# A change to a kernel

A Trainium2 kernel in raw Bass. Each change is traced through the code before it is run; then its result is given, and at the end why.

## The inputs

From the reference program:

~~~python
D_MODEL = 1024
BATCH = 1
SEQ = 1024
DEPTH = 1
CHUNK = 64
RET_HEADS = 8
RET_DQK = 64
RET_DV = 128
SB_HEADS = 8
SB_DH = 64
SB_BLOCK = 128
D_FF = 4 * D_MODEL
ROPE_BASE = 10000.0
EPS = 1e-6
RET_QK = RET_HEADS * RET_DQK
RET_V = RET_HEADS * RET_DV
SB_W = SB_HEADS * SB_DH
IN_SPLITS = (RET_QK, RET_QK, RET_V, RET_V, SB_W, SB_W, SB_W, D_MODEL, D_MODEL)
D_IN = 2 * RET_QK + 2 * RET_V + 3 * SB_W + 2 * D_MODEL
kernel_name = "hybrid_retention_stickbreaking_block"
_drawn_inputs = setup_inputs
def setup_inputs(seed: int = 0) -> dict:
    key = jax.random.key(seed)
    ks = jax.random.split(key, 18)
    nrm = jax.random.normal
    f32 = jnp.float32
    x = nrm(ks[0], (BATCH, SEQ, D_MODEL), f32)
    c = nrm(ks[1], (BATCH, D_MODEL), f32)
    offset = jax.random.randint(ks[2], (BATCH, 1), 0, 256, dtype=jnp.int32) * CHUNK
    positions = (offset + jnp.arange(SEQ, dtype=jnp.int32)[None, :]).astype(jnp.int32)
    ada_w = nrm(ks[3], (DEPTH, D_MODEL, 6 * D_MODEL), f32) * D_MODEL ** -0.5
    ada_b = 0.01 * nrm(ks[4], (DEPTH, 6 * D_MODEL), f32)
    pre_mix_g = 1.0 + 0.02 * nrm(ks[5], (DEPTH, D_MODEL), f32)
    post_mix_g = 1.0 + 0.02 * nrm(ks[6], (DEPTH, D_MODEL), f32)
    pre_ffn_g = 1.0 + 0.02 * nrm(ks[7], (DEPTH, D_MODEL), f32)
    post_ffn_g = 1.0 + 0.02 * nrm(ks[8], (DEPTH, D_MODEL), f32)
    w_in = nrm(ks[9], (DEPTH, D_MODEL, D_IN), f32) * D_MODEL ** -0.5
    ret_gn_g = 1.0 + 0.02 * nrm(ks[10], (DEPTH, RET_V), f32)
    w_ret_branch = nrm(ks[11], (DEPTH, RET_V, D_MODEL), f32) * RET_V ** -0.5
    w_sb_branch = nrm(ks[12], (DEPTH, SB_W, D_MODEL), f32) * SB_W ** -0.5
    w_out = nrm(ks[13], (DEPTH, D_MODEL, D_MODEL), f32) * D_MODEL ** -0.5
    w_ff1 = nrm(ks[14], (DEPTH, D_MODEL, D_FF), f32) * D_MODEL ** -0.5
    w_ff2 = nrm(ks[15], (DEPTH, D_FF, D_MODEL), f32) * D_FF ** -0.5
    return {"x": x, "c": c, "positions": positions, "ada_w": ada_w, "ada_b": ada_b,
            "pre_mix_g": pre_mix_g, "post_mix_g": post_mix_g, "pre_ffn_g": pre_ffn_g,
            "post_ffn_g": post_ffn_g, "w_in": w_in, "ret_gn_g": ret_gn_g,
            "w_ret_branch": w_ret_branch, "w_sb_branch": w_sb_branch, "w_out": w_out,
            "w_ff1": w_ff1, "w_ff2": w_ff2}
def setup_inputs(seed=0):
    import zlib
    import numpy as np
    out = dict(_drawn_inputs(seed))
    spreads = {}
    factors = {'ada_b': 3.199,
     'pre_mix_g': 3.441,
     'post_mix_g': 4.805,
     'pre_ffn_g': 53.121,
     'post_ffn_g': 81.11,
     'ret_gn_g': 60.729}
    for name, (base, spread) in spreads.items():
        noise = np.random.default_rng([zlib.crc32(name.encode()), seed]).standard_normal(out[name].shape)
        drawn = base * np.exp(spread * noise) if base else spread * noise
        out[name] = __import__('jax').numpy.asarray(drawn.astype(out[name].dtype))
    for name, factor in factors.items():
        out[name] = (out[name] * factor).astype(out[name].dtype)
    return out
~~~

## The kernel

This version passes the check below. Parts that the changes do not touch are left out, as marked.

~~~python
import math
from contextlib import ExitStack
import numpy as np
import concourse.bass as bass
from concourse import mybir
P = 128
D = 1024
S = 1024
T = S // P
KC = D // P
HALF = 512
CHUNK = 64
RET_HEADS, RET_DK, RET_DV = 8, 64, 128
SB_HEADS, SB_DH = 8, 64
D_FF = 4 * D
EPS = 1e-6
IN_SPLITS = (512, 512, 1024, 1024, 512, 512, 512, D, D)
PIECE = 2048
RAW = PIECE // 2
STICK_G, STICK_TILES = 2, 16
GATE_G, GATE_TILES = 2, 16
RET_G, RET_TILES = 4, 20
# ... lines 23 to 30 left out
PC_FF = PC_OUT + OUT_G
PIECES = PC_FF + 4 * FF_G
TL_STICK = 1
TL_GATE = TL_STICK + STICK_G * STICK_TILES
TL_RET = TL_GATE + GATE_G * GATE_TILES
# ... lines 36 to 38 left out
EA_STICK = 16
EA_GATE = EA_STICK + 16 * STICK_G
EA_RET = EA_GATE + 8 * GATE_G
EA_MERGE = EA_RET + 8 * RET_G
EA_OUT = EA_MERGE + 4 * MERGE_G
EA_FF = EA_OUT + OUT_TILES * OUT_G
EV_GATE = 0
EV_RET = EV_GATE + 8 * GATE_G
EV_MERGE = EV_RET + 12 * RET_G
EV_FF = EV_MERGE + 4 * MERGE_G
ADA_V = 8
RAW_STICK = 0
RAW_STICK_IT = 6 + 2 * ADA_V
RAW_GATE = RAW_STICK + STICK_G * RAW_STICK_IT
RAW_RET = RAW_GATE + 6 * GATE_G
RAW_MERGE = RAW_RET + 6 * RET_G
RAW_OUT = RAW_MERGE + 4 * MERGE_G
RAW_FF = RAW_OUT + 2 * OUT_G
# ... lines 57 to 62 stand in the diff
    def __init__(self, eng, sem):
        self.eng, self.sem, self.n, self.add = eng, sem, 0, None
    def __call__(self, instruction):
        self.n += 1
        instruction.then_inc(self.sem, 1)
        self.eng.wait_ge(self.sem, self.n if self.add is None else self.add + self.n)
    def enter(self, it, per):
        self.add, self.first, self.per = it * per, self.n, per
# ... lines 71 to 77 stand in the diff
    ctx = ExitStack()
    with ctx:
        def sem(name):
            return ctx.enter_context(nc.semaphore(name))
        def sb(name, shape, dt, c=ctx):
            return c.enter_context(nc.sbuf_tensor(name, shape, dt))
        w_hi = sb("w_hi", [P, 2, PIECE], f32r)
        w_lo = sb("w_lo", [P, 2, PIECE], f32r)
        raw = sb("raw", [P, 2, RAW], f32)
        id_f = sb("id_f", [P, P], f32)
# ... lines 88 to 91 left out
        ones = sb("ones", [P, 1], f32)
# ... lines 93 to 95 left out
        with ExitStack() as c:
            a_hi = sb("a_hi", [P, KC, S], f32r, c)
            a_lo = sb("a_lo", [P, KC, S], f32r, c)
# ... lines 99 to 108 left out
        with ExitStack() as c:
# ... lines 110 to 116 left out
            msk_f = sb("msk_f", [P, P], f32, c)
            scale1 = sb("scale1", [P, KC], f32, c)
            shift1 = sb("shift1", [P, KC], f32, c)
        with ExitStack() as c:
# ... lines 121 to 135 stand in the diff
            with ExitStack() as c2:
                m1s = sb("m1s", [P, KC, S], f32, c2)
        with ExitStack() as c:
            r_hi = sb("r_hi", [P, KC, S], f32r, c)
            r_lo = sb("r_lo", [P, KC, S], f32r, c)
            with ExitStack() as c2:
                qk = sb("qk", [P, T, 256], f32, c2)
# ... lines 143 to 161 left out
        ps = ctx.enter_context(nc.psum_tensor("ps", [P, 8, HALF], f32))
        pg = ps[:, 0:4, :]
        px = ps[:, 4:8, :]
        o_banks = ps[:, 3:5, 0:RET_DV]
        s_banks = ps[:, 5:7, 0:P]
        kv_bank = ps[:, 7, 0:2 * RET_DV]
# ... lines 168 to 173 stand in the diff
        w_split = sem("w_split")
        gemm_done = sem("gemm_done")
        ev_act, ev_dve = sem("ev_act"), sem("ev_dve")
        ada_sum = sem("ada_sum")
        ada_acc = sem("ada_acc")
        ada_mm, ada_ev, mods_out = sem("ada_mm"), sem("ada_ev"), sem("mods_out")
        act_own, dve_own = sem("act_own"), sem("dve_own")
# ... lines 181 to 186 stand in the diff
        m1_out, m1_in, cols_in, cols_ready = sem("m1_out"), sem("m1_in"), sem("cols_in"), sem("cols_ready")
        dp_in, rot_done, qk_tr, qkT_ready = [sem("dp_in0"), sem("dp_in1")], sem("rot_done"), sem("qk_tr"), sem("qkT_ready")
        kdec_done, s_done, st_ready, kv_done = sem("kdec_done"), sem("s_done"), sem("st_ready"), sem("kv_done")
        state_done, o_done, o_copied = sem("state_done"), sem("o_done"), sem("o_copied")
        rvar_ready, rroot_done, rnorm_done = sem("rvar_ready"), sem("rroot_done"), sem("rnorm_done")
# ... lines 192 to 203 left out
        def _(sp):
            def load(src, slot, after):
                if after is not None:
                    sp.wait_ge(*after)
                sp.dma_start(raw[:, slot, :], src).then_inc(raw_full[slot], 16)
# ... lines 209 to 216 left out
            sp.dma_start(xs[:, 4:8, :], xv[:, 4:8, :]).then_inc(x_in1, 16)
            for n in range(ADA_V):
                sp.dma_start(ada_s[:, 2 * n:2 * n + 2, :],
                             ada[2 * n:2 * n + 2, :, :].rearrange("k p n -> p k n")).then_inc(ada_in[n], 16)
            load(wstream[2, :, :], 0, (w_split, 2))
            load(wstream[3, :, :], 1, (w_split, 4))
# ... lines 223 to 241 stand in the diff
                         (w_split, 4 * n + 2 * slot - 2))
            ov = out.rearrange("(t p) d -> p t d", p=P)
            for t in range(T):
                sp.wait_ge(fin_ready, t + 1)
                sp.dma_start(ov[:, t, :], y[:, t, :]).then_inc(out_done, 16)
            sp.wait_ge(out_done, 16 * T)
        @block.gpsimd
        def _(pool):
            def piece(n, use, slot, free):
                if free is not None:
                    pool.wait_ge(gemm_done, free)
                for h in range(2):
                    part = slice(h * RAW, (h + 1) * RAW)
                    pool.wait_ge(raw_full[h], 16 * use)
                    nc.gpsimd.tensor_tensor(w_hi[:, slot, part], raw[:, h, :], zero[:, 0:1].broadcast_to([P, RAW]), ALU.add).then_inc(w_split, 1)
                    pool.wait_ge(w_split, 4 * n + 2 * h + 1)
                    nc.gpsimd.tensor_tensor(w_lo[:, slot, part], raw[:, h, :], w_hi[:, slot, part].bitcast(f32),
# ... lines 259 to 269 stand in the diff
                    piece(PC_RET + 6 * g + j, RAW_RET // 2 + 6 * g + j + 1, slot,
                          TL_RET + 2 * RET_TILES * g + free)
            with pool.Fori(0, MERGE_G) as g:
                for j, slot, free in ((0, 0, -4), (1, 1, 0)):
# ... lines 274 to 282 left out
        def _(pe):
            def tile(outp, lhs, rhs, chunks, sem=gemm_done):
                for k in range(chunks):
# ... lines 286 to 288 left out
                    last = nc.tensor.matmul(outp, ll, rh, start=False, stop=(k == chunks - 1))
                last.then_inc(sem, 1)
            def piece_T(n, slot, xh, xl, free, banks=pg, chunks=KC, cols=256, order=TT, sem=gemm_done):
                pe.wait_ge(w_split, 4 * n + 4)
                for j, (m, th) in enumerate(order):
                    if free(j) is not None:
                        pe.wait_ge(*free(j))
                    tile(banks[:, j % 4, :],
                         lambda k: tuple(w[:, slot, k * cols + m * P:k * cols + (m + 1) * P] for w in (w_hi, w_lo)),
                         lambda k: (xh[:, k, th * HALF:(th + 1) * HALF], xl[:, k, th * HALF:(th + 1) * HALF]),
                         chunks, sem)
            def piece_N(n, slot, xh, xl, free, chunks=KC, cols=256, after=None, tiles=range(T)):
                pe.wait_ge(w_split, 4 * n + 4)
                for t in tiles:
                    if free(t) is not None:
                        pe.wait_ge(*free(t))
                    tile(pg[:, t % 4, 0:cols],
                         lambda k: (xh[:, k, t * P:(t + 1) * P], xl[:, k, t * P:(t + 1) * P]),
                         lambda k: tuple(w[:, slot, k * cols:(k + 1) * cols] for w in (w_hi, w_lo)),
                         chunks)
                    if after:
                        after(t)
            pe.sem_inc(gemm_done, 1)
            pe.wait_ge(smalls_in, 64)
            def x_transposed(u):
                th, c = divmod(u, KC)
                pe.wait_ge(n1_x, 4 * (th + 1))
                bank, left = norm_bank(u)
                if left:
                    pe.wait_ge(ev_act, left)
                for q in range(4):
                    last = nc.tensor.transpose(bank[:, q * P:(q + 1) * P],
                                               xs[:, 4 * th + q, c * P:(c + 1) * P], id_f[:, :])
                last.then_inc(n1_tr, 1)
            for u in range(7):
                x_transposed(u)
# ... lines 325 to 391 stand in the diff
                piece_T(n, g % 2, a_hi, a_lo, lambda j: (ev_dve, ev - 3 + j) if g else None)
                piece_T(n + 1, 1 - g % 2, a_hi, a_lo, lambda j: (ev_act, ea + j + 1))
                piece_T(n + 2, g % 2, sbt_hi, sbt_lo, lambda j: (ev_act, ea + j + 5) if j < 4 else (ev_dve, ev + j - 3),
                        chunks=4, cols=HALF, order=tuple((m, th) for m in range(4) for th in range(2)))
            def ret_group(g, sub, it):
                ea, ev = EA_RET + 8 * g, EV_RET + 12 * g
                n = PC_RET + 3 * g
                def qk_transposed(i):
# ... lines 400 to 402 left out
                    for m in range(2):
                        last = nc.tensor.transpose(px[:, i % 2, m * P:(m + 1) * P], qk[:, i, m * P:(m + 1) * P], id_f[:, :])
# ... lines 405 to 408 left out
                def scores(i):
                    pe.wait_ge(qkT_ready, 8 * g + (8 if i == 0 else i + 1))
                    for h in range(2):
                        last = nc.tensor.matmul(s_banks[:, h, :], qkT[64 * h:64 * h + 64, i, P:2 * P],
                                                qkT[64 * h:64 * h + 64, i, 0:P], start=True, stop=True)
                    last.then_inc(s_done, 1)
# ... lines 415 to 517 left out
        def _(act):
# ... lines 519 to 533 left out
            for u in range(16):
                c = u % KC
                act.wait_ge(n1_tr, u + 1)
                if u >= 2:
                    act.wait_ge(n1_split, 2 * (u - 1))
                nc.scalar.activation(hf[:, u % 2, :], norm_bank(u)[0], ACT.Identity, bias=shift1[:, c:c + 1],
# ... lines 540 to 574 stand in the diff
            for g in range(GATE_G):
                for j in range(8):
                    m, th = TT[j % 4]
                    act.wait_ge(gemm_done, TL_GATE + GATE_TILES * g + j + 1)
                    nc.scalar.activation(m1s[:, 4 * g + 2 * (j // 4) + m, th * HALF:(th + 1) * HALF],
                                         pg[:, j % 4, :], ACT.Sigmoid).then_inc(ev_act, 1)
            act.wait_ge(ev_dve, 8 * GATE_G)
            act.dma_start(m1_dram[:, :, :], m1s[:, :, :]).then_inc(m1_out, 16)
            def ret_group(g, sub):
                act.dma_start(dp[:, sub, :, :], dprime[ds(g, 1), :, :, :].rearrange("a p h n -> (a p) h n")).then_inc(dp_in[sub], 16)
                tl = TL_RET + RET_TILES * g
# ... lines 586 to 698 left out
        def _(dve):
            own = Steps(dve, dve_own)
            V = nc.vector
            dve.sem_inc(gl_mm, 2)
            dve.sem_inc(ff_lo, 2)
# ... lines 704 to 711 stand in the diff
            own(V.tensor_copy(pos_f[:, :], pos_i[:, :]))
# ... lines 713 to 726 stand in the diff
                own(V.reciprocal(tiny[:, 24 + a:28 + a], tiny[:, 16 + a:20 + a]))
                for i in range(a, a + 4):
                    V.tensor_scalar(xs[:, i, :], xs[:, i, :], tiny[:, 24 + i:25 + i], None, ALU.mult).then_inc(n1_x, 1)
            norm_x(0)
            for i in range(T):
                last = V.tensor_scalar(ang[:, i, :], sm[:, C_FREQ:C_FREQ + 32], pos_f[:, i:i + 1], None, ALU.mult)
# ... lines 733 to 737 left out
            for bits in (6, 15, 24, 40):
                part = math.floor(rest * 2.0 ** bits) / 2.0 ** bits if bits < 40 else float(np.float32(rest))
                rest -= part
                own(V.scalar_tensor_tensor(ang[:, :, :], angk[:, :, :], -part, ang[:, :, :], ALU.mult, ALU.add))
            pi = float(np.nextafter(np.float32(math.pi), np.float32(0)))
            V.tensor_scalar(ang[:, :, :], ang[:, :, :], pi, -pi, ALU.min, ALU.max).then_inc(ang_ready, 1)
            dve.wait_ge(ang_ready, 1)
            V.scalar_tensor_tensor(angk[:, :, :], ang[:, :, :], -1.0, ang[:, :, :], ALU.mult, ALU.max).then_inc(ang_ready, 1)
# ... lines 746 to 752 stand in the diff
                    V.tensor_scalar(sums, ada_s[:, n, :], silu_c[:, 0:1], None, ALU.mult).then_inc(ada_sum, 1)
                else:
                    dve.wait_ge(ada_sum, n)
                    V.scalar_tensor_tensor(sums, ada_s[:, n, :], silu_c[:, k:k + 1], sums, ALU.mult, ALU.add).then_inc(ada_sum, 1)
            dve.wait_ge(ada_mm, 2)
            own(V.tensor_tensor(scale1[:, :], px[:, 3, 0:KC], sm[:, C_ADAB + 8:C_ADAB + 16], ALU.add))
            V.scalar_tensor_tensor(scale1[:, :], scale1[:, :], 1.0, sm[:, C_PREMIX:C_PREMIX + KC], ALU.add, ALU.mult).then_inc(ada_ev, 1)
            V.tensor_tensor(shift1[:, :], px[:, 3, KC:2 * KC], sm[:, C_ADAB:C_ADAB + 8], ALU.add).then_inc(ada_ev, 1)
            for u in range(16):
                th, c = divmod(u, KC)
                cols = slice(th * HALF, (th + 1) * HALF)
                dve.wait_ge(ev_act, u + 1)
# ... lines 765 to 811 stand in the diff
            V.tensor_tensor(shift2[:, :], shift2[:, :], sm[:, C_ADAB + 24:C_ADAB + 32], ALU.add).then_inc(cols_ready, 1)
            for g in range(GATE_G):
                for j in range(8):
                    m, th = divmod(j, 2)
                    dst = m1s[:, 4 * g + m, th * HALF:(th + 1) * HALF]
# ... lines 817 to 819 left out
            def ret_group(g, sub, it):
                tl, ev = TL_RET + RET_TILES * g, EV_RET + 12 * g
                def psum4(i):
                    return pg[:, i % 4, 0:256].rearrange("p (a h d) -> p a h d", a=4, h=2)
                for i in range(T):
                    dve.wait_ge(gemm_done, tl + i + 1)
                    dst = qk[:, i, :].rearrange("p (a h d) -> p a h d", a=4, h=2)
# ... lines 827 to 894 left out
                def low(u):
                    th, h = divmod(u, 2)
                    cols = slice(th * HALF, (th + 1) * HALF)
                    dve.wait_ge(r_hi_done, 4 * g + u + 1)
                    hi, lo = (t[:, ds(2 * g + h, 1), cols].rearrange("p a n -> p (a n)") for t in (r_hi, r_lo))
                    V.tensor_tensor(lo, wide[:, u % 2, :], hi.bitcast(f32), ALU.subtract).then_inc(r_lo_done, 1)
# ... lines 901 to 988 left out
            def ff_group(g):
# ... lines 990 to 994 left out
                for j in range(16):
                    d, t = divmod(j, 8)
                    dst = y[:, t, d * HALF:(d + 1) * HALF]
# ... lines 998 to 1006 left out
def weight_pieces(w_in, w_ret, w_sb, w_out, w_ff1, w_ff2):
    at = dict(zip(("qr", "kr", "vr", "gr", "qs", "ks", "vs", "ar", "as"), np.cumsum((0,) + IN_SPLITS[:-1])))
    def tall(w, *cols):
        block = np.concatenate([w[:, a:a + n] for a, n in cols], axis=1)
        return block.reshape(KC, P, 256).transpose(1, 0, 2).reshape(P, PIECE)
    def flat(w, row, col):
# ... lines 1013 to 1019 stand in the diff
        ps += [tall(w_in, (at["qr"] + 128 * g, 128), (at["kr"] + 128 * g, 128)),
               tall(w_in, (at["vr"] + 256 * g, 256)), tall(w_in, (at["gr"] + 256 * g, 256))]
    for g in range(MERGE_G):
        ps += [tall(w_in, (at["ar"] + 256 * g, 256)), tall(w_ret, (256 * g, 256))]
# ... lines 1024 to 1043 left out
def kernel(x, c, positions, ada_w, ada_b, pre_mix_g, post_mix_g, pre_ffn_g, post_ffn_g,
# ... lines 1045 to 1047 left out
    A = lambda a: np.asarray(a)
    cols = lambda v: np.asarray(v).reshape(-1, P).T
# ... lines 1050 to 1052 left out
    smalls = np.concatenate([cols(A(c)[0]), cols(A(pre_mix_g)[0]), cols(A(pre_ffn_g)[0])] + [cols(ab[v]) for v in range(6)]
                            + [cols(A(ret_gn_g)[0]), kdec, row2, row, chunk, freq], axis=1)
    aw = A(ada_w)[0].reshape(KC, P, 6, D).transpose(2, 0, 1, 3)
    n = np.arange(P)
# ... lines 1057 to 1063 stand in the diff
        "maskd": np.where(n[None, :] < n[:, None], 0.0, -1e30).astype(np.float32),
        "dprime": dp,
        "adab": ab,
        "postg": np.stack([A(post_mix_g)[0], A(post_ffn_g)[0]]),
# ... lines 1068 to 1077 left out
~~~

## The check

Each version is built for the chip and then run in the instruction-level simulator with its race detector on. The run must end, and the outputs must be finite and agree with the reference within bounds. A version can fail by a data race, a semaphore race, a deadlock, NaN or inf, wrong values, a read of memory that it has not written, or a refusal by the build. The simulator fills memory that was never written with NaN and refuses most reads of bytes that still belong to an earlier tile.

## Change 1, to the kernel above

~~~diff
--- before.py
+++ after.py
@@ -57,6 +57,10 @@
 C_C, C_PREMIX, C_PREFFN, C_ADAB, C_GN = 0, 8, 16, 24, 72
 C_KDEC, C_ROW2, C_ROW, C_CHUNK, C_FREQ, C_END = 80, 88, 96, 104, 108, 140
 MIX = [(c, slice(0, S)) for c in range(6)] + [(c, slice(th * HALF, (th + 1) * HALF)) for th in range(2) for c in (6, 7)]
+STICK_TILE = ([("q", 0, 0), ("k", 0, 1)] + [("v", t, (2 + t) % 4) for t in range(4)] +
+              [("q", 1, 1), ("k", 1, 3)] + [("v", t, 1 + 2 * (t % 2)) for t in range(4, 8)] +
+              [("q", 0, 0), ("k", 0, 1), ("q", 1, 1), ("k", 1, 3)])
+STICK_BESIDE = ({1: 6, 3: 7, 4: 8, 5: 9, 6: 10, 7: 11}, {3: 14, 7: 15})
 ADA_ORDER = (1, 0, 2, 4, 3, 5)
 TT = ((0, 0), (1, 0), (0, 1), (1, 1))
 class Steps:
@@ -71,7 +75,7 @@
     def leave(self, turns):
         assert self.n - self.first == self.per, (self.n - self.first, self.per)
         self.n, self.add = self.first + turns * self.per, None
-def build_block(nc, x, wstream, ada, smalls, pos, ident, maskd, dprime, adab, postg, out, m1_dram, mods, x2_dram):
+def build_block(nc, x, wstream, ada, ada_rows, smalls, pos, ident, maskd, dprime, adab, postg, out, m1_dram, mods, x2_dram):
     f32, f32r, bf16, i32 = mybir.dt.float32, mybir.dt.float32r, mybir.dt.bfloat16, mybir.dt.int32
     ALU, ACT = mybir.AluOpType, mybir.ActivationFunctionType
     ds = bass.ds
@@ -121,15 +125,14 @@
             sbt_hi = sb("sbt_hi", [P, 4, S], f32r, c)
             sbt_lo = sb("sbt_lo", [P, 4, S], f32r, c)
             with ExitStack() as c2:
-                qT = sb("qT", [P, 2, S], f32, c2)
-                kT = sb("kT", [P, 2, S], f32, c2)
+                qk_hi = sb("qk_hi", [P, 2, S], f32r, c2)
+                qk_lo = sb("qk_lo", [P, 2, S], f32r, c2)
                 vs = sb("vs", [P, T, 256], f32, c2)
+                aT = sb("aT", [P, 2, S], f32, c2)
                 sg = sb("sg", [P, 2, S], f32, c2)
-                pr = sb("pr", [P, 2, S + 8], f32, c2)
-                uu = sb("uu", [P, S], f32, c2)
-                aT = sb("aT", [P, 2, S], f32, c2)
-                on = sb("on", [P, 256], f32, c2)
-                acc = sb("acc", [P, D], f32, c2)
+                uu = sb("uu", [P, 2, S + 8], f32, c2)
+                on = sb("on", [P, P], f32, c2)
+                acc = sb("acc", [P, HALF], f32, c2)
                 silu_c = sb("silu_c", [P, KC], f32, c2)
                 id_b = sb("id_b", [P, P], bf16, c2)
                 msk_b = sb("msk_b", [P, P], bf16, c2)
@@ -168,6 +171,9 @@
         def norm_bank(u):
             bank = u if u < 7 else 0 if u == 7 else 2 + (u - 8) % 5
             return ps[:, bank, :], 0 if u < 7 else 1 if u == 7 else u - 5 if u < 13 else u - 4
+        def at_bank(u):
+            first = u % 2 if u < 8 else 0
+            return px[:, first:2, :].rearrange("p a n -> p (a n)")
         smalls_in, x_in0, x_in1, c_ready = sem("smalls_in"), sem("x_in0"), sem("x_in1"), sem("c_ready")
         raw_full = [sem("raw_full0"), sem("raw_full1")]
         zero_set = sem("zero_set")
@@ -181,6 +187,7 @@
         ang_ready, trig_done = sem("ang_ready"), sem("trig_done")
         n1_root, n1_x, n1_tr, n1_split = sem("n1_root"), sem("n1_x"), sem("n1_tr"), sem("n1_split")
         ada_in = [sem(f"ada_in{n}") for n in range(ADA_V)]
+        qk_low, ada_half = sem("qk_low"), sem("ada_half")
         z_done, sg_done, scan_done, a_done = sem("z_done"), sem("sg_done"), sem("scan_done"), sem("a_done")
         at_tr, at_ready, av_done = sem("at_tr"), sem("at_ready"), sem("av_done")
         on_ready, on_tr, sbt_ready = sem("on_ready"), sem("on_tr"), sem("sbt_ready")
@@ -223,19 +230,29 @@
             with sp.Fori(0, STICK_G) as g:
                 def weight(j, after):
                     load(wstream[ds(6 * g + j, 1), :, :].rearrange("a p n -> (a p) n"), j % 2, after)
-                for j in (4, 5):
-                    weight(j, (w_split, 12 * g + 2 * j - 2))
-                for v in range(2):
-                    for k in range(ADA_V):
-                        n = ADA_V * v + k
-                        src = ada[ds(2 * ADA_V * (g + 1) + n, 1), :, :].rearrange("a p n -> (a p) n")
-                        after = (w_split, 12 * g + 10 + 2 * n) if n < 2 else (ada_acc, 2 * ADA_V * g + n - 1)
-                        load(src, n % 2, after)
-                    if v == 1:
-                        for j in range(6, 10):
-                            weight(j, (ada_acc, 2 * ADA_V * g + 2 * ADA_V - 7 + j) if j < 8 else (w_split, 12 * g + 2 * j - 2))
-                    sp.wait_ge(ada_ev, 4 * g + 2 * v + 2 + 2)
-                    sp.dma_start(mods[ds(2 * g + v, 1), :], acc[0:1, :]).then_inc(mods_out, 16)
+                def ada_half_in(m, after):
+                    load(ada_rows[ds(16 * g + m, 1), :, :].rearrange("a p n -> (a p) n"), m % 2, after)
+                def row_out(sub, hv):
+                    sp.wait_ge(ada_ev, 2 + 4 * g + 2 * sub + hv + 1)
+                    sp.dma_start(mods[ds(2 * g + sub, 1), hv * HALF:(hv + 1) * HALF], acc[0:1, :]).then_inc(mods_out, 16)
+                for m in range(16):
+                    sub, n = divmod(m, 8)
+                    if m == 8:
+                        for j in (4, 5):
+                            weight(j, (ada_acc, 16 * g + 3 + j))
+                    if m == 12:
+                        for j in (6, 7):
+                            weight(j, (ada_acc, 16 * g + 5 + j))
+                    after = {0: (w_split, 12 * g + 6), 1: (w_split, 12 * g + 8), 8: (w_split, 12 * g + 10), 9: (w_split, 12 * g + 12),
+                             12: (w_split, 12 * g + 14), 13: (w_split, 12 * g + 16)}.get(m, (ada_acc, 16 * g + m - 1))
+                    ada_half_in(m, after)
+                    if n == 5:
+                        row_out(sub, 0)
+                    if m == 9:
+                        row_out(0, 1)
+                for j in (8, 9):
+                    weight(j, (ada_acc, 16 * g + 7 + j))
+                row_out(1, 1)
             with sp.Fori(PC_GATE + 2, PIECES) as n:
                 for slot in range(2):
                     load(wstream[ds(2 * n + slot, 1), :, :].rearrange("a p n -> (a p) n"), slot,
@@ -259,11 +276,12 @@
                                             ALU.subtract).then_inc(w_split, 1)
             nc.gpsimd.memset(zero[:, :], 0.0).then_inc(zero_set, 1)
             pool.wait_ge(zero_set, 1)
+            piece(0, 1, 0, TL_STICK)
+            piece(1, 2, 1, TL_STICK)
             with pool.Fori(0, STICK_G) as g:
-                for j, slot, free in ((0, 0, 0), (1, 1, 0), (2, 0, 4)):
-                    piece(3 * g + j, RAW_STICK // 2 + (RAW_STICK_IT // 2) * g + j + 1, slot,
-                          TL_STICK + STICK_TILES * g + free)
-            for j, free in enumerate((0, 0, 4, 8, 16, 20)):
+                for j, use, slot, free in ((2, 7, 0, 8), (3, 10, 0, 16), (4, 13, 1, 12)):
+                    piece(3 * g + j, (RAW_STICK_IT // 2) * g + use, slot, TL_STICK + STICK_TILES * g + free)
+            for j, free in ((2, 4), (3, 8), (4, 16), (5, 20)):
                 piece(PC_GATE + j, RAW_GATE // 2 + j + 1, j % 2, TL_GATE + free)
             with pool.Fori(0, RET_G // 2) as g:
                 for j, slot, free in ((0, 0, 0), (1, 1, 0), (2, 0, 8), (3, 1, 16), (4, 0, 20), (5, 1, 28)):
@@ -325,67 +343,119 @@
             for v in range(2):
                 pe.wait_ge(ada_sum, ADA_V * (v + 1))
                 for c in range(KC):
-                    last = nc.tensor.matmul(px[:, 3, v * KC + c:v * KC + c + 1], (acc, uu)[v][:, c * P:(c + 1) * P],
+                    last = nc.tensor.matmul(px[:, 3, v * KC + c:v * KC + c + 1], sg[:, v, c * P:(c + 1) * P],
                                             ones[:, 0:1], start=True, stop=True)
                 last.then_inc(ada_mm, 1)
             for u in range(7, 16):
                 x_transposed(u)
+            def passes(outp, hi, lo, r_hi_, r_lo_, start, stop):
+                nc.tensor.matmul(outp, hi, r_hi_, start=start, stop=False)
+                nc.tensor.matmul(outp, hi, r_lo_, start=False, stop=False)
+                return nc.tensor.matmul(outp, lo, r_hi_, start=False, stop=stop)
+            def stick_pair(g, sub):
+                G, base = 2 * g + sub, 32 * g + 16 * sub
+                def scores(s):
+                    i, h = divmod(s, 2)
+                    if s == 8:
+                        pe.wait_ge(qk_low, 8 * g + 4 * sub + 4)
+                        if sub == 0:
+                            pe.wait_ge(ev_act, EA_STICK + 16 * g + 12)
+                    w, rows_ = (i + 1) * P, slice(64 * h, 64 * h + 64)
+                    if s >= 2:
+                        pe.wait_ge(sg_done, 2 * base + 2 * (s - 1))
+                    for o in range(0, w, HALF):
+                        n = min(HALF, w - o)
+                        bank = pg[:, 2 * h + o // HALF, :]
+                        passes(bank[:, 0:n], *(t[rows_, 0, i * P:(i + 1) * P] for t in (qk_hi, qk_lo)),
+                               *(t[rows_, 1, o:o + n] for t in (qk_hi, qk_lo)), True, o + n < w)
+                    nc.tensor.matmul(bank[:, n - P:n], id_b[:, :], msk_b[:, :], start=False, stop=True).then_inc(z_done, 1)
+                def weights_transposed(u):
+                    i, first = u // 2, (u % 2 if u < 8 else 0)
+                    pe.wait_ge(a_done, base + u + 1)
+                    if u >= 8:
+                        pe.wait_ge(at_ready, base + u)
+                    elif u >= 2:
+                        pe.wait_ge(at_ready, base + u - 1)
+                    for b in range(i + 1):
+                        last = nc.tensor.transpose(px[:, first + b // 4, (b % 4) * P:(b % 4 + 1) * P],
+                                                   sg[:, u % 2, b * P:(b + 1) * P], id_f[:, :])
+                    last.then_inc(at_tr, 1)
+                def times_v(u):
+                    i, h = divmod(u, 2)
+                    pe.wait_ge(at_ready, base + u + 1)
+                    if h == 0 and i:
+                        pe.wait_ge(on_ready, 8 * G + i)
+                    e = slice((2 * sub + h) * SB_DH, (2 * sub + h + 1) * SB_DH)
+                    for b in range(i + 1):
+                        last = nc.tensor.matmul(px[:, 2, h * SB_DH:(h + 1) * SB_DH], aT[:, u % 2, b * P:(b + 1) * P],
+                                                vs[:, b, e], start=(b == 0), stop=(b == i))
+                    if h == 1:
+                        last.then_inc(av_done, 1)
+                def ada_row(hv):
+                    pe.wait_ge(ada_acc, 8 * G + 4 * (hv + 1))
+                    nc.tensor.matmul(px[0:1, 3, :], ones[:, 0:1], acc[:, :], start=True, stop=True).then_inc(ada_mm, 1)
+                def beside(s, part):
+                    if sub == 1 or s < 4:
+                        per = 4 if sub == 0 else 2
+                        j, first = (6, 14)[sub] + per * s // KC, per * s % KC + per // 2 * part
+                        stick_tile(g, j, first, first + per // 2)
+                    else:
+                        stick_tile(g, 8 + s - 4, 4 * part, 4 * part + 4)
+                for s in range(16 + 5):
+                    if s < 16:
+                        scores(s)
+                    if s < 8:
+                        beside(s, 0)
+                    if 2 <= s < 18:
+                        weights_transposed(s - 2)
+                    if s < 8:
+                        beside(s, 1)
+                    if 3 <= s < 19:
+                        times_v(s - 3)
+                    if s == 5:
+                        ada_row(0)
+                    if s >= 6 and s % 2 == 0:
+                        i = s // 2 - 3
+                        pe.wait_ge(on_ready, 8 * G + i + 1)
+                        if i == 0:
+                            pe.wait_ge(ada_ev, 2 + 2 * G + 1)
+                        else:
+                            pe.wait_ge(sbt_ready, 16 * G + 2 * i)
+                        nc.tensor.transpose(px[:, 3, 0:P], on[:, :], id_f[:, :]).then_inc(on_tr, 1)
+                pe.wait_ge(sbt_ready, 16 * G + 16)
+                ada_row(1)
+            def stick_tile(g, j, k0=0, k1=KC):
+                kind, tok, bank = STICK_TILE[j]
+                piece = 1 if kind == "v" else 0 if j < 12 else 2
+                slot, ea, low = piece % 2, EA_STICK + 16 * g, 8 * g
+                if k0 == 0:
+                    if j in (0, 2, 12):
+                        pe.wait_ge(w_split, 4 * (3 * g + piece) + 4)
+                    if j in (0, 2):
+                        pe.wait_ge(n1_split, 16 if j == 0 else 32)
+                    left = {4: (qk_low, low + 1), 5: (qk_low, low + 2), 6: (ev_act, ea + 6), 7: (ev_act, ea + 4), 8: (qk_low, low + 3),
+                            9: (qk_low, low + 4), 10: (ev_act, ea + 9), 11: (ev_act, ea + 10), 14: (qk_low, low + 6)}.get(j)
+                    if left:
+                        pe.wait_ge(*left)
+                for k in range(k0, k1):
+                    if kind == "v":
+                        l, r_ = ((a[:, k, tok * P:(tok + 1) * P] for a in (a_hi, a_lo)), (w[:, slot, k * 256:(k + 1) * 256] for w in (w_hi, w_lo)))
+                    else:
+                        m = "qk".index(kind)
+                        l, r_ = ((w[:, slot, k * 256 + m * P:k * 256 + (m + 1) * P] for w in (w_hi, w_lo)),
+                                 (a[:, k, tok * HALF:(tok + 1) * HALF] for a in (a_hi, a_lo)))
+                    last = passes(pg[:, bank, 0:256 if kind == "v" else HALF], *l, *r_, k == 0, k == KC - 1)
+                if k1 == KC:
+                    last.then_inc(gemm_done, 1)
             with pe.Fori(0, STICK_G) as g:
-                ea = EA_STICK + 16 * g
-                piece_T(3 * g, 0, a_hi, a_lo, lambda j: (n1_split, 16 * (j // 2 + 1)))
-                piece_T(3 * g + 1, 1, a_hi, a_lo, lambda j: (ev_act, ea + j + 1))
-                piece_N(3 * g + 2, 0, a_hi, a_lo, lambda j: (ev_act, ea + j + 5))
-                pe.wait_ge(ev_act, ea + 16)
-                for s in range(32 + 5):
-                    if s < 32:
-                        i, h = divmod(s, 4)
-                        w, rows_ = (i + 1) * P, slice(64 * (h % 2), 64 * (h % 2) + 64)
-                        if s >= 2:
-                            pe.wait_ge(sg_done, 64 * g + 2 * (s - 1))
-                        for o in range(0, w, HALF):
-                            n = min(HALF, w - o)
-                            bank = pg[:, 2 * (s % 2) + o // HALF, :]
-                            nc.tensor.matmul(bank[:, 0:n], qT[rows_, h // 2, i * P:(i + 1) * P],
-                                             kT[rows_, h // 2, o:o + n], start=True, stop=(o + n < w))
-                        nc.tensor.matmul(bank[:, n - P:n], id_b[:, :], msk_b[:, :],
-                                         start=False, stop=True).then_inc(z_done, 1)
-                    if 2 <= s < 34:
-                        u = s - 2
-                        pe.wait_ge(a_done, 32 * g + u + 1)
-                        if u:
-                            pe.wait_ge(at_ready, 32 * g + u)
-                        for b in range(u // 4 + 1):
-                            last = nc.tensor.transpose(px[:, b // 4, (b % 4) * P:(b % 4 + 1) * P],
-                                                       sg[:, u % 2, b * P:(b + 1) * P], id_f[:, :])
-                        last.then_inc(at_tr, 1)
-                    if 3 <= s < 35:
-                        u = s - 3
-                        i, h = divmod(u, 4)
-                        pe.wait_ge(at_ready, 32 * g + u + 1)
-                        if h == 0 and i:
-                            pe.wait_ge(on_ready, 8 * g + i)
-                        for b in range(i + 1):
-                            last = nc.tensor.matmul(px[:, 2, h * SB_DH:(h + 1) * SB_DH], aT[:, u % 2, b * P:(b + 1) * P],
-                                                    vs[:, b, h * SB_DH:(h + 1) * SB_DH], start=(b == 0), stop=(b == i))
-                        if h == 3:
-                            last.then_inc(av_done, 1)
-                    if s >= 8 and s % 4 == 0:
-                        i = s // 4 - 2
-                        pe.wait_ge(on_ready, 8 * g + i + 1)
-                        if i in (1, 2, 5, 6):
-                            pe.wait_ge(ada_ev, 4 * g + 2 + {1: 1, 2: 2, 5: 3, 6: 4}[i])
-                        if i:
-                            pe.wait_ge(sbt_ready, 16 * g + 2 * i)
-                        for m in range(2):
-                            last = nc.tensor.transpose(px[:, 3, m * P:(m + 1) * P], on[:, m * P:(m + 1) * P], id_f[:, :])
-                        last.then_inc(on_tr, 1)
-                    if s in (10, 14, 26, 30):
-                        v, half = divmod((10, 14, 26, 30).index(s), 2)
-                        pe.wait_ge(ada_acc, 2 * ADA_V * g + ADA_V * (v + 1))
-                        pe.wait_ge(sbt_ready, 16 * g + 2 * ((s - 8) // 4 + 1))
-                        nc.tensor.matmul(px[0:1, 3, :], ones[:, 0:1], acc[:, half * HALF:(half + 1) * HALF],
-                                         start=True, stop=True).then_inc(ada_mm, 1)
-                pe.wait_ge(sbt_ready, 16 * g + 16)
+                for j in range(6):
+                    stick_tile(g, j)
+                pe.wait_ge(ev_act, EA_STICK + 16 * g + 6)
+                stick_pair(g, 0)
+                stick_tile(g, 12)
+                stick_tile(g, 13)
+                pe.wait_ge(qk_low, 8 * g + 6)
+                stick_pair(g, 1)
             for g in range(GATE_G):
                 ea, ev = EA_GATE + 8 * g, EV_GATE + 8 * g
                 n = PC_GATE + 3 * g
@@ -540,35 +610,38 @@
                                      scale=scale1[:, c:c + 1]).then_inc(ev_act, 1)
             act.wait_ge(n1_split, 32)
             with act.Fori(0, STICK_G) as g:
-                tl, ea = TL_STICK + STICK_TILES * g, EA_STICK + 16 * g
-                for j in range(16):
-                    act.wait_ge(gemm_done, tl + j + 1)
-                    m, th = TT[j % 4]
-                    if j < 4:
-                        nc.scalar.activation(qT[:, m, th * HALF:(th + 1) * HALF], pg[:, j % 4, :], ACT.Copy,
-                                             scale=SB_DH ** -0.5).then_inc(ev_act, 1)
-                    elif j < 8:
-                        nc.scalar.activation(kT[:, m, th * HALF:(th + 1) * HALF], pg[:, j % 4, :], ACT.Copy).then_inc(ev_act, 1)
+                def high(j):
+                    act.wait_ge(gemm_done, TL_STICK + STICK_TILES * g + j + 1)
+                    kind, tok, bank = STICK_TILE[j]
+                    if kind == "v":
+                        nc.scalar.activation(vs[:, tok, :], pg[:, bank, 0:256], ACT.Copy).then_inc(ev_act, 1)
                     else:
-                        nc.scalar.activation(vs[:, j - 8, :], pg[:, j % 4, 0:256], ACT.Copy).then_inc(ev_act, 1)
-                for s in range(34):
-                    if s < 32:
-                        w, b = (s // 4 + 1) * P, s % 2
-                        z = pg[:, 2 * b:2 * b + 2, :].rearrange("p a n -> p (a n)")[:, 0:w]
-                        act.wait_ge(z_done, 32 * g + s + 1)
+                        nc.scalar.activation(qk_hi[:, "qk".index(kind), tok * HALF:(tok + 1) * HALF], pg[:, bank, :], ACT.Copy,
+                                             scale=SB_DH ** -0.5 if kind == "q" else 1.0).then_inc(ev_act, 1)
+                def pair(base, beside):
+                    for s in range(18):
+                        if s < 16:
+                            w, b = (s // 2 + 1) * P, s % 2
+                            z = pg[:, 2 * b:2 * b + 2, :].rearrange("p a n -> p (a n)")[:, 0:w]
+                            act.wait_ge(z_done, base + s + 1)
+                            if s >= 2:
+                                act.wait_ge(at_tr, base + s - 1)
+                            nc.scalar.activation(sg[:, b, 0:w], z, ACT.Sigmoid).then_inc(sg_done, 1)
+                            nc.scalar.activation(uu[:, b, S - w:S], z, ACT.Sigmoid, scale=-1.0).then_inc(sg_done, 1)
                         if s >= 2:
-                            act.wait_ge(at_tr, 32 * g + s - 1)
-                        nc.scalar.activation(sg[:, b, 0:w], z, ACT.Sigmoid).then_inc(sg_done, 1)
-                        if s:
-                            act.wait_ge(scan_done, 32 * g + s)
-                        nc.scalar.activation(uu[:, 0:w], z, ACT.Sigmoid, scale=-1.0).then_inc(sg_done, 1)
-                    if s >= 2:
-                        u = s - 2
-                        w = (u // 4 + 1) * P
-                        act.wait_ge(at_tr, 32 * g + u + 1)
-                        nc.scalar.activation(aT[:, u % 2, 0:w], px[:, 0:2, :].rearrange("p a n -> p (a n)")[:, 0:w],
-                                             ACT.Copy).then_inc(at_ready, 1)
-            act.wait_ge(mods_out, 16 * 4)
+                            u = s - 2
+                            w = (u // 2 + 1) * P
+                            act.wait_ge(at_tr, base + u + 1)
+                            nc.scalar.activation(aT[:, u % 2, 0:w], at_bank(u)[:, 0:w], ACT.Copy).then_inc(at_ready, 1)
+                        if s in beside:
+                            high(beside[s])
+                for j in range(6):
+                    high(j)
+                pair(32 * g, STICK_BESIDE[0])
+                for j in (12, 13):
+                    high(j)
+                pair(32 * g + 16, STICK_BESIDE[1])
+            act.wait_ge(mods_out, 16 * 8)
             with nc.allow_non_contiguous_dma(reason="two short vectors, one value per partition"):
                 act.dma_start(scale2[:, :], mods[1, :].rearrange("(c p) -> p c", p=P)).then_inc(cols_in, 16)
                 act.dma_start(shift2[:, :], mods[2, :].rearrange("(c p) -> p c", p=P)).then_inc(cols_in, 16)
@@ -704,8 +777,8 @@
             V.memset(ones[:, :], 1.0)
             V.memset(tiny[:, 90:91], math.pi / 2)
             V.memset(tiny[:, 91:92], EPS)
-            V.memset(pr[:, 0, S:S + 8], 1.0)
-            own(V.memset(pr[:, 1, S:S + 8], 1.0))
+            V.memset(uu[:, 0, S:S + 8], 1.0)
+            own(V.memset(uu[:, 1, S:S + 8], 1.0))
             dve.wait_ge(smalls_in, 64)
             V.tensor_copy(id_b[:, :], id_f[:, :])
             own(V.tensor_copy(msk_b[:, :], msk_f[:, :]))
@@ -713,14 +786,6 @@
             dve.wait_ge(c_ready, 1)
             V.tensor_tensor(silu_c[:, :], silu_c[:, :], sm[:, C_C:C_C + KC], ALU.mult).then_inc(c_ready, 1)
             dve.wait_ge(c_ready, 2)
-            def ada_step(k, n, slot, use):
-                dve.wait_ge(raw_full[slot], 16 * use)
-                if k == 0:
-                    V.tensor_scalar(acc[:, :], raw[:, slot, :], silu_c[:, 0:1], None, ALU.mult).then_inc(ada_acc, 1)
-                else:
-                    dve.wait_ge(ada_acc, n)
-                    V.scalar_tensor_tensor(acc[:, :], raw[:, slot, :], silu_c[:, k:k + 1], acc[:, :],
-                                           ALU.mult, ALU.add).then_inc(ada_acc, 1)
             def norm_x(th):
                 dve.wait_ge(n1_root, th + 1)
                 a = 4 * th
@@ -746,7 +811,7 @@
             norm_x(1)
             for n in range(2 * ADA_V):
                 v, k = divmod(n, ADA_V)
-                sums = (acc, uu)[v][:, :]
+                sums = sg[:, v, :]
                 if k % 2 == 0:
                     dve.wait_ge(ada_in[n // 2], 16)
                 if k == 0:
@@ -765,47 +830,73 @@
                 V.tensor_copy(a_hi[:, c, cols], hf[:, u % 2, :]).then_inc(n1_split, 1)
                 dve.wait_ge(n1_split, 2 * u + 1)
                 V.tensor_tensor(a_lo[:, c, cols], hf[:, u % 2, :], a_hi[:, c, cols].bitcast(f32), ALU.subtract).then_inc(n1_split, 1)
+            def ada_step(g, sub, n):
+                m, slot = 8 * sub + n, n % 2
+                dve.wait_ge(raw_full[slot], 16 * ((RAW_STICK_IT // 2) * g + 3 + m // 2 + max(0, m // 4 - 1)))
+                if n % 4:
+                    dve.wait_ge(ada_acc, 16 * g + m)
+                elif n:
+                    dve.wait_ge(mods_out, 64 * g + 32 * sub + 16)
+                for e in range(2):
+                    k = 2 * (n % 4) + e
+                    part = raw[:, slot, e * HALF:(e + 1) * HALF]
+                    if e:
+                        dve.wait_ge(ada_half, 16 * g + m + 1)
+                    if k == 0:
+                        last = V.tensor_scalar(acc[:, :], part, silu_c[:, 0:1], None, ALU.mult)
+                    else:
+                        last = V.scalar_tensor_tensor(acc[:, :], part, silu_c[:, k:k + 1], acc[:, :], ALU.mult, ALU.add)
+                    last.then_inc((ada_half, ada_acc)[e], 1)
+            def stick_pair(g, sub, low):
+                G, base = 2 * g + sub, 32 * g + 16 * sub
+                def ada_row(hv):
+                    dve.wait_ge(ada_mm, 2 + 2 * G + hv + 1)
+                    V.tensor_copy(acc[0:1, :], px[0:1, 3, :]).then_inc(ada_ev, 1)
+                for s in range(22):
+                    if s == 6:
+                        ada_row(0)
+                    if s >= 5 and s % 2 == 1 and s <= 19:
+                        i = (s - 5) // 2
+                        dve.wait_ge(av_done, 8 * G + i + 1)
+                        if i:
+                            dve.wait_ge(on_tr, 8 * G + i)
+                        V.tensor_copy(on[:, :], px[:, 2, 0:P]).then_inc(on_ready, 1)
+                    if s >= 7 and s % 2 == 1:
+                        i = (s - 7) // 2
+                        dve.wait_ge(on_tr, 8 * G + i + 1)
+                        hi, lo = (t[:, ds(G, 1), i * P:(i + 1) * P].rearrange("p a n -> p (a n)") for t in (sbt_hi, sbt_lo))
+                        V.tensor_copy(hi, px[:, 3, 0:P]).then_inc(sbt_ready, 1)
+                        dve.wait_ge(sbt_ready, 16 * G + 2 * i + 1)
+                        V.tensor_tensor(lo, px[:, 3, 0:P], hi.bitcast(f32), ALU.subtract).then_inc(sbt_ready, 1)
+                    if s < 4:
+                        ada_step(g, sub, s)
+                    if 9 <= s < 13:
+                        ada_step(g, sub, s - 5)
+                    if s < 16:
+                        w, b = (s // 2 + 1) * P, s % 2
+                        prod = uu[:, b, S - w:S][:, ::-1]
+                        dve.wait_ge(sg_done, 2 * base + 2 * s + 2)
+                        V.tensor_tensor_scan(prod, prod, prod, 1.0, ALU.mult, ALU.bypass).then_inc(scan_done, 1)
+                        dve.wait_ge(scan_done, base + s + 1)
+                        V.tensor_tensor(sg[:, b, 0:w], sg[:, b, 0:w], uu[:, b, S - w + 1:S + 1], ALU.mult).then_inc(a_done, 1)
+                    j = STICK_BESIDE[sub].get(s)
+                    if j and STICK_TILE[j][0] != "v":
+                        low(j)
+                ada_row(1)
+                dve.wait_ge(mods_out, 64 * g + 32 * sub + 32)
             with dve.Fori(0, STICK_G) as g:
-                for s in range(38):
-                    if s >= 7 and s % 4 == 3:
-                        i = s // 4 - 1
-                        if i < 8:
-                            dve.wait_ge(av_done, 8 * g + i + 1)
-                            if i:
-                                dve.wait_ge(on_tr, 8 * g + i)
-                            V.tensor_copy(on[:, :], px[:, 2, 0:256]).then_inc(on_ready, 1)
-                    if s >= 9 and s % 4 == 1:
-                        i = s // 4 - 2
-                        if i < 8:
-                            dve.wait_ge(on_tr, 8 * g + i + 1)
-                            dst = [t[:, ds(2 * g, 2), i * P:(i + 1) * P] for t in (sbt_hi, sbt_lo)]
-                            src = px[:, 3, 0:256].rearrange("p (a n) -> p a n", a=2)
-                            V.tensor_copy(dst[0], src).then_inc(sbt_ready, 1)
-                            dve.wait_ge(sbt_ready, 16 * g + 2 * i + 1)
-                            V.tensor_tensor(dst[1], src, dst[0].bitcast(f32), ALU.subtract).then_inc(sbt_ready, 1)
-                    if s in (11, 15, 27, 31):
-                        e = (11, 15, 27, 31).index(s)
-                        half = e % 2
-                        dve.wait_ge(ada_mm, 4 * g + 2 + e + 1)
-                        V.tensor_copy(acc[0:1, half * HALF:(half + 1) * HALF], px[0:1, 3, :]).then_inc(ada_ev, 1)
-                    if s < 32 and s % 16 < 8:
-                        v, k = divmod(s, 16)
-                        if k == 0:
-                            if v:
-                                dve.wait_ge(mods_out, 32 * g + 16)
-                        n = ADA_V * v + k
-                        if k == 0 and v == 0:
-                            dve.wait_ge(ada_mm, 4 * g + 2)
-                        ada_step(k, 2 * ADA_V * g + n, n % 2,
-                                 (RAW_STICK + 6) // 2 + (RAW_STICK_IT // 2) * g + n // 2 + 1)
-                    if s < 32:
-                        w, b = (s // 4 + 1) * P, s % 2
-                        dve.wait_ge(sg_done, 64 * g + 2 * s + 2)
-                        V.tensor_tensor_scan(pr[:, b, S - w:S][:, ::-1], uu[:, 0:w][:, ::-1], uu[:, 0:w][:, ::-1],
-                                             1.0, ALU.mult, ALU.bypass).then_inc(scan_done, 1)
-                        dve.wait_ge(scan_done, 32 * g + s + 1)
-                        V.tensor_tensor(sg[:, b, 0:w], sg[:, b, 0:w], pr[:, b, S - w + 1:S + 1], ALU.mult).then_inc(a_done, 1)
-                dve.wait_ge(mods_out, 32 * g + 32)
+                def low(j):
+                    dve.wait_ge(ev_act, EA_STICK + 16 * g + j + 1)
+                    kind, tok, bank = STICK_TILE[j]
+                    m, cols = "qk".index(kind), slice(tok * HALF, (tok + 1) * HALF)
+                    V.scalar_tensor_tensor(qk_lo[:, m, cols], pg[:, bank, :], 1.0 if m else SB_DH ** -0.5,
+                                           qk_hi[:, m, cols].bitcast(f32), ALU.mult, ALU.subtract).then_inc(qk_low, 1)
+                low(0)
+                low(1)
+                stick_pair(g, 0, low)
+                low(12)
+                low(13)
+                stick_pair(g, 1, low)
             dve.wait_ge(cols_in, 32)
             own(V.tensor_tensor(scale2[:, :], scale2[:, :], sm[:, C_ADAB + 32:C_ADAB + 40], ALU.add))
             own(V.scalar_tensor_tensor(scale2[:, :], scale2[:, :], 1.0, sm[:, C_PREFFN:C_PREFFN + KC], ALU.add, ALU.mult))
@@ -1013,7 +1104,9 @@
         return w[row:row + HALF, col:col + HALF].reshape(4, P, HALF).transpose(1, 0, 2).reshape(P, PIECE)
     ps = []
     for g in range(STICK_G):
-        ps += [tall(w_in, (at[n] + 256 * g, 256)) for n in ("qs", "ks", "vs")]
+        a, b = 256 * g, 256 * g + 128
+        ps += [tall(w_in, (at["qs"] + a, 128), (at["ks"] + a, 128)), tall(w_in, (at["vs"] + a, 256)),
+               tall(w_in, (at["qs"] + b, 128), (at["ks"] + b, 128))]
     for g in range(GATE_G):
         ps += [tall(w_in, (at["as"] + 512 * g + 256 * j, 256)) for j in range(2)] + [flat(w_sb, 0, 512 * g)]
     for g in range(RET_G):
@@ -1057,7 +1150,9 @@
     ins = {
         "x": A(x)[0],
         "wstream": weight_pieces(*(A(w)[0] for w in (w_in, w_ret_branch, w_sb_branch, w_out, w_ff1, w_ff2))),
-        "ada": np.concatenate([aw[v] for v in ADA_ORDER]),
+        "ada": np.concatenate([aw[v] for v in ADA_ORDER[:2]]),
+        "ada_rows": np.concatenate([aw[v][:, :, h * HALF:(h + 1) * HALF].reshape(4, 2, P, HALF).transpose(0, 2, 1, 3).reshape(4, P, RAW)
+                                    for v in ADA_ORDER[2:] for h in range(2)]),
         "smalls": smalls,
         "pos": A(positions)[0].reshape(T, P).T,
         "ident": np.eye(P, dtype=np.float32),
~~~

### Trace

1. Hunks, in order.
- `STICK_TILE`, `STICK_BESIDE`: 16 projection tiles with banks of `pg`.
- `ada_rows` input.
- SBUF: `qk_hi`/`qk_lo` replace `qT`/`kT`; `pr` removed; `uu` [P,2,S+8]; `on` [P,128]; `acc` [P,512].
- `at_bank`: px banks 0/1.
- Semaphores `qk_low`, `ada_half`.
- SP: raw load order, `row_out` halves.
- Pool: piece order, `use`, `free`.
- PE: ada sums from `sg`; `stick_pair`, `stick_tile`.
- ACT: `high`, `pair`; the wait on `scan_done` before `uu` is removed; `mods_out` 128.
- DVE: memsets, `ada_step`, in-place scan, `low`.
- Host: piece and ada layouts.

2. Raw slot counts. Per slot, pieces 0 and 1 are uses 1, 2. For g=0: m0..7 are uses 3-6, piece 2 use 7, m8,9 use 8, m10,11 use 9, piece 3 use 10, m12..15 uses 11, 12, piece 4 use 13. Pool has 7, 10, 13. DVE `3 + m//2 + max(0, m//4-1)` gives m=8: 8, m=12: 11, m=15: 12. The step per g is 11 = 22//2. Piece 7 lands at use 24; piece 8 expects 22+2+1=25. `weight(4)` waits `ada_acc` 7 (m6, the last reader of slot 0). m8 waits `w_split` 10 (piece 2, h=0). The counts agree.

3. Pool `free`. Piece 2 overwrites slot 0 after `gemm_done` 1+8: tiles 0, 1, 6, 7 read piece 0, done. Piece 3 waits 17, after tiles 12-15. Piece 4 waits 13, after v tiles up to 11. Deadlock? Piece 3 needs tile 15 (PE s=7 of sub 1). m12 needs piece 3 and is consumed at DVE s=9. PE s≤7 needs `a_done` for u≤5 and `ada_acc` of m8..11 only. No cycle.

4. `uu` without the `scan_done` wait. ACT at s writes `uu[:, b]`, last read by DVE's `tensor_tensor` of s-2 (`a_done`). ACT waits `at_tr >= base+s-1`; that transpose waited `a_done >= base+u+1` with u=s-2. Ordered. For s<2 the previous pair's `at_tr` waits up to base+16 cover it. Column S holds 1.0 from the memset. The read `S-w+1:S+1` stays inside S+8.

5. `sg` as ada sums. PE's ada matmuls read `sg`; DVE waits `ada_mm` 2 before `n1_split`, and ACT waits `n1_split` 32 before any sigmoid into `sg`. Closed there.

6. Banks in sub 0. For s<8, w≤512, so scores use pg banks 0 and 2 only.
- scores(0), bank 0: tile 4 evacuated by `ev_act >= ea+6`; `low(0)` covered by tile 4's `qk_low` 1.
- Tile 6, bank 1 (s=0,1): after `ev_act` ea+6; `low(1)` covered by tile 5's wait.
- Tile 7, bank 3 (s=2,3); tile 8, bank 1 at s=4 waits `qk_low` 3 (`low(6)`, DVE s=1); tile 9 waits 4 (`low(7)`, DVE s=3).
- Tiles 10, 11 wait ea+9, ea+10. ACT does `high(8)` at s=4 and `high(9)` at s=5, in `ev_act` order.
- s=8 waits `qk_low` 4 and ea+12 before banks 1 and 3 join the scores.
`high` and `low` read one bank, but `low` waits `ev_act` for `high`, so they do not overlap.

7. Deadlock in the beside loop? ACT s=4: `high(8)` needs PE s=4 part 1, after `weights_transposed(2)`, which needs `a_done` 3 and `at_ready` 1. DVE s=2 needs `ada_step` n=2 (m2, after `ada_acc` 1) and ACT s=2. DVE s=1 `low(6)` needs `high(6)`, needing PE s=1 only. DVE s=3 `low(7)` needs PE s=3, needing `a_done` 2. All go forward.

8. Does tile 12 overwrite `qk_hi` or banks early? Tile 12 writes bank 0, tile 13 bank 1, with no `left`. The last readers are sigmoids s=14 (banks 0-1). PE passed `a_done` base+16, which follows `sg_done` for s=15. `high(12)` rewrites `qk_hi[:,0,0:512]` after `gemm_done`, later than all scores; the Trainium skill, "PSUM — Partial Sum Buffer", states matmuls start and complete in program order. In sub 1, `high(14)` writes token half 1 while scores s<8 read half 0 only, and earlier readers precede tile 14. Tile 15, bank 3: last read by sigmoids s=15, covered as above. s=8 waits `qk_low` 8. For g=1, tiles 0-3 follow `sbt_ready` 16G+16.

9. `at_bank`. u<8 uses px bank u%2. ACT reads `at_bank(u)[:, 0:w]` with w≤512, one bank. The transpose u waits `at_ready >= base+u-1` (copy u-2, same bank). u=8 waits base+8. u=0,1 follow `times_v(15)`'s wait for base+16. ACT's write of `aT[:, u%2]` against `times_v(u-2)` (PE step u+1): ACT waits `at_tr` for transpose u, at step u+2, later in PE order. Closed.

10. px bank 3 and `acc`. `ada_row(0)` at PE s=5 waits `ada_acc` 8G+4; the bank's earlier reader is DVE's `ada_row(1)` copy of the previous pair. DVE issues that copy, then `low(12)`, `low(13)`; PE waits `qk_low` +6. The copy carries `ada_ev`, and DVE waits `mods_out`, which SP issues after `ada_ev`, so completion is known. For G=0 the `scale1`/`shift1` reads precede `n1_split`, via ACT's use of them (the wait on `ada_ev` is left out). i=0 transpose waits `ada_ev` 2+2G+1. `ada_row(1)` waits `sbt_ready` 16G+16. DVE overwrites `acc[0:1]` after `ada_mm`; n=4 waits `mods_out` 64g+32sub+16.

11. Can different DMAs meet a `mods_out` wait? `row_out(0,0)` is issued after m=5's load. m4 waits `ada_acc` 3, m5 waits 4; neither needs n=4, so no cycle. `row_out(0,1)` at m=9: m8 needs piece 2, needing `weight(4,5)` (`ada_acc` 7, 8) and `gemm_done` 9; all precede DVE's final `mods_out` 32. Each `row_out` waits an `ada_ev` that comes after DVE saw the previous `mods_out`, so one DMA is in flight. At g=1, m0 waits `w_split` 18 (piece 4, h=0), needing `ada_acc` 15 and, since Pool does piece 3 first, `gemm_done` 17.

12. px bank 2. `times_v` h=0 with i=0 has no `on_ready` wait; the previous pair's `on` copy is covered by `on_ready` 8G+8. The h=1 group's `start` clears bits after h=0's group has ended, leaving data intact. `on` at i=0 is covered by `on_tr` for i=7, waited at DVE s=21.

13. Values. Row layout: n gives half n//4, chunk pair n%4, matching `k = 2*(n%4)+e`. Pair G maps to q/k columns 128G, v columns `(2*sub+h)*64`, `sbt` chunk G. The mask matmul adds onto set bits; interleaved tile groups use other banks. `low` scales by the power of two 0.125.

14. Legality and space. c2 per partition: before 8·5+4+1+4 ≈ 57 KiB, after 8·5+0.5+2 ≈ 50.5 KiB; correcting the first, qT, kT, vs, sg, pr, aT make 48+9 = 57, and qk_hi, qk_lo, vs, aT, sg, uu make 48+2.5. It shrinks. New forms: f32r matmuls with K=64 at partition 64, an in-place scan. The Trainium skill does not say whether these are refused. `low` has one PSUM tensor input.

15. Weighing. No count disagrees and no cycle appears. The riskiest new access is ACT's write of `uu[:, b, S-w:S]`, closed by `act.wait_ge(at_tr, base + s - 1)`. A build refusal of the new f32r forms, or a race resting on left-out lines, remains possible. The forecast is a pass.

Verdict before the run: it passes the check (chance of passing: 66 in 100).

### Result

The version passed the check.

## Why change 1 passed

A near version failed with a data race:

~~~text
PsumBankConflict: PSUM bank conflict (core 0): PE WRITE(ps) and the earlier Activation READ(ps) both use PSUM bank 2, partitions 0-31, and nothing orders them: the earlier instruction is Activation instruction #27 and engine PE is only synchronized with Activation instructions through #24.
Prior Instruction I-6561 : ACT Activation wait:S[n1_split]>=24 out=[dt.float32@hf_set+512:[[1024, 128], [1, 512]]] in=[dt.float32@ps_set+1024:[[4096, 128], [1, 512]], dt.float32@shift1_set+5:[[8, 128], [1, 1]], dt.float32@scale1_set+5:[[8, 128], [1, 1]], 0] func=ActivationFunctionType.Identity  update:S[ev_act]++1
[cut]
~~~

From that version to this one (the hunks that bear on the fault; 3 others are left out):

~~~diff
--- before.py
+++ after.py
@@ -435,5 +432,5 @@
                     if j in (0, 2, 12):
                         pe.wait_ge(w_split, 4 * (3 * g + piece) + 4)
-                    if j in (0, 6):
+                    if j in (0, 2):
                         pe.wait_ge(n1_split, 16 if j == 0 else 32)
                     left = {4: (qk_low, low + 1), 5: (qk_low, low + 2), 6: (ev_act, ea + 6), 7: (ev_act, ea + 4), 8: (qk_low, low + 3),
~~~

The exposed place is the first use of `pg` banks by `stick_tile`. Bank 2 goes to tile 2, `("v", 0, 2)`. `norm_bank` gives bank `2 + (u - 8) % 5`, which is bank 2 for u=8 and u=13. ACT reads it there with `Identity`, `shift1` and `scale1`.

The message names that read: `wait:S[n1_split]>=24` is `2 * (u - 1)` at u=13, and `shift1_set+5` is c=5.

The near version had `if j in (0, 6)`, so tile 2 stood behind `n1_split` 16 only, which covers u≤7. PE's other link to ACT is `norm_bank`'s `left`, at most `ev_act` 11 at u=15, which covers u≤10. That is three activations short of u=13, matching #24 against #27. The writer is cut from the message; in the printed code the first PE write to bank 2 after `x_transposed(13)` is tile 2's first matmul.

The passing version has `if j in (0, 2)`, so tile 2 waits `n1_split` 32. DVE raises that only after waiting `ev_act` u+1 for every u up to 15, so all ACT reads of banks 2 and 3 (u=13, 14) have completed. Tiles 0 and 1 use banks 0 and 1, last read at u=7 and u=1, which 16 covers.

The rule comes from the Trainium skill, "PSUM — Partial Sum Buffer": two engines on one bank and quadrant at once raise a collision error, so a semaphore must order them.

The trace in hindsight. The trace passed over the deciding place. Step 6 checks bank reuse from tile 4 onward and never sets tiles 0-3 against ACT's reads of `norm_bank(u)`; the wait `n1_split` 32 at j=2 is not quoted anywhere. Step 15 therefore ranks the `uu` write as riskiest, while the near version broke on bank 2. The counts of steps 2 and 3 and the waits of steps 4, 8 and 9 recount correctly. Step 14's first sums are false: 8·5+4+1+4 is 49 and 8·5+0.5+2 is 42.5; its recount with six 8 KiB tensors, 57 and 50.5, is right. Step 3's "only" leaves out PE's waits at s=6 on `on_ready` and `ada_ev`; DVE raises them at its s=5 and s=6, before s=9, so no cycle follows. Step 10 rested on a left-out `ada_ev` wait. The pass settles the doubt of step 14 for the build and the simulator: the K=64 f32r matmuls and the in-place scan are accepted. On the chip these are not run.

To carry over. When a change reassigns PSUM banks at the start of a phase, list for each bank the last read or write of each other engine in the preceding phase and check that the first matmul into it stands behind a wait on a count that covers them, not only behind one for its own input data.
